# A change to a kernel

A Trainium2 kernel in raw Bass. Each change is traced through the code before it is run; then its result is given, and at the end why.

## The inputs

From the reference program:

~~~python
D_MODEL = 1024
BATCH = 1
SEQ = 256
DEPTH = 1
GRID_W = 64
CTX_LEN = 256
HEAD_DIM = 64
ROPE_THETA = 10000.0
NORM_EPS = 1e-6
Q_BLOCK = 128
DIFF_HEADS = 4
DIFF_V_DIM = 2 * HEAD_DIM
DIFF_WIDTH = DIFF_HEADS * DIFF_V_DIM
GQA_Q_HEADS = 8
GQA_KV_HEADS = 2
GQA_GROUP = GQA_Q_HEADS // GQA_KV_HEADS
GQA_WIDTH = GQA_Q_HEADS * HEAD_DIM
MIX_WIDTH = DIFF_WIDTH + GQA_WIDTH
GQA_KV_WIDTH = GQA_KV_HEADS * HEAD_DIM
IN_COLS = 3 * DIFF_WIDTH + GQA_WIDTH + 2 * GQA_KV_WIDTH
_IN_SPLITS = (DIFF_WIDTH, 2 * DIFF_WIDTH, 3 * DIFF_WIDTH,
              3 * DIFF_WIDTH + GQA_WIDTH, 3 * DIFF_WIDTH + GQA_WIDTH + GQA_KV_WIDTH)
PEER_HEADS = 8
PEER_N_KEYS = 128
PEER_N_EXPERTS = PEER_N_KEYS * PEER_N_KEYS
PEER_QUERY_DIM = 256
PEER_HALF = PEER_QUERY_DIM // 2
PEER_TOPK = 16
PEER_CHUNK = 128
DEPTH_2 = 2
MIX_WIDTH_2 = D_MODEL
FOURIER_WIDTH = MIX_WIDTH_2 // 2
N_HEADS = (MIX_WIDTH_2 - FOURIER_WIDTH) // HEAD_DIM
N_KV_HEADS = 2
KV_GROUP = N_HEADS // N_KV_HEADS
BLOCK = 128
def setup_inputs(seed=0):
    out = dict(first_inputs(seed))
    for name, value in second_inputs(seed + 1).items():
        if name != "x":
            out[name + "_2"] = value
    return out
def setup_inputs(seed=0):
    import zlib
    import numpy as np
    out = dict(_drawn_inputs(seed))
    spreads = {}
    factors = {'norm1_g': 8.0,
     'norm2_g': 8.0,
     'diff_lq1': 8.0,
     'diff_lq2': 3.224,
     'diff_subln_g': 7.713,
     'gqa_q_norm_g': 8.0,
     'gqa_k_norm_g': 8.0,
     'peer_wq': 3.511,
     'peer_subkeys': 3.488,
     'peer_u': 3.946,
     'peer_v': 3.521,
     'norm1_2': 3.694,
     'b_fourier_2': 3.774,
     'q_norm_2': 8.0,
     'k_norm_2': 8.0,
     'sink_2': 8.0,
     'g_fourier_out_2': 6.167,
     'g_attn_out_2': 5.327,
     'norm2_2': 5.524,
     'conv_b_2': 5.462}
    for name, (base, spread) in spreads.items():
        noise = np.random.default_rng([zlib.crc32(name.encode()), seed]).standard_normal(out[name].shape)
        drawn = base * np.exp(spread * noise) if base else spread * noise
        out[name] = __import__('jax').numpy.asarray(drawn.astype(out[name].dtype))
    for name, factor in factors.items():
        out[name] = (out[name] * factor).astype(out[name].dtype)
    return out
~~~

## The kernel

This version passes the check below. Parts that the changes do not touch are left out, as marked.

~~~python
from contextlib import ExitStack
import numpy as np
import concourse.bass as bass
from concourse import mybir
F32 = mybir.dt.float32
F32R = mybir.dt.float32r
U32 = mybir.dt.uint32
ALU = mybir.AluOpType
ACT = mybir.ActivationFunctionType
AX = mybir.AxisListType
P = 128
D = 1024
S = 256
NC = S // P
KD = D // P
# ... lines 16 to 21 left out
PH = 8
TOPK = 16
NKEY = 128
# ... lines 25 to 29 left out
RING = 4
SLOT = 4096
MOD_A = 4
MOD_B = 6
MOD_C = 2
IN1 = 5
OUT1 = 2
OUT_AT = MOD_A + IN1 + MOD_B
B1_SLOTS = OUT_AT + OUT1 + MOD_C
MODS = MOD_A + MOD_B + MOD_C
# ... lines 40 to 47 left out
assert LSLOTS % RING == 0
# ... lines 49 to 55 left out
def slot_end(j):
    return sum(n for i, n in SPLIT if i <= j)
P_O, P_UP, P_DOWN = slot_end(2), slot_end(6), slot_end(6 + UP)
# ... lines 59 to 66 stand in the diff
LPAR = dict(n1=8, n2=8, qn=64, kn=64, sink=8, gmix=8, bf=512, conv=FT * 8)
def offsets(widths):
    out, at = {}, 0
# ... lines 70 to 83 left out
class Chain:
    def __init__(self, eng, sem, passed):
        self.eng, self.sem, self.passed, self.base, self.n = eng, sem, passed, 0, 0
    def run(self, ins, settle=False):
        ins.then_inc(self.sem, 1)
        self.n += 1
        self.eng.wait_ge(self.sem, self.base + self.n)
        if settle:
            self.eng.sem_inc(self.passed, 1)
    def enter(self, var, per):
        self.start, self.per = self.base + self.n, per
        self.base, self.n = self.start + var * per, 0
# ... lines 96 to 102 stand in the diff
        def sem(name):
            return stack.enter_context(nc.semaphore(name))
        ring = sb("ring", [P, RING, SLOT])
        with nc.sbuf_tensor("arena", [P, 82 * 256], F32) as arena, nc.sbuf_tensor("hT", [P, KD, S], F32) as hT, \
                nc.sbuf_tensor("skb", [P, 2 * PH * NKEY], F32) as skb, nc.sbuf_tensor("wqb", [P, KD, 256], F32) as wqb:
            pass
        arena_r = sb("arena_r", [P, 82 * 256], F32R)
        hH = sb("hH", [P, KD, S], F32R)
        skb_r = sb("skb_r", [P, 2 * PH * NKEY], F32R)
        wqb_r = sb("wqb_r", [P, KD * 256], F32R)
        sil4 = sb("sil4", [P, KD, 4], F32R)
        xr = sb("xr", [P, NC, D])
        cst = sb("cst", [P, CW])
        lps = sb("lps", [P, LAYERS, LW])
# ... lines 117 to 124 stand in the diff
        ps = stack.enter_context(nc.psum_tensor("ps", [P, 8, 512], F32))
        def area(kb, *shape, of=arena):
            n = int(np.prod(shape))
            a = of[:, kb * 256:kb * 256 + n]
            if len(shape) == 2:
                return a.rearrange("p (a b) -> p a b", a=shape[0])
            if len(shape) == 3:
                return a.rearrange("p (a b c) -> p a b c", a=shape[0], b=shape[1])
            return a
# ... lines 134 to 139 left out
        ident = con("ident")
# ... lines 141 to 170 left out
        oL = area(0, KD, S, of=arena_r)
        wHo = [area(kb, PIECE, of=arena_r) for kb in (8, 22, 32)]
        wLo = [area(kb, PIECE, of=arena_r) for kb in (12, 26, 36)]
# ... lines 174 to 188 stand in the diff
        kraw2 = area(16, NC, 128)
        qrow2 = area(17, NC, 512)
        krow2 = area(21, NC, 128)
# ... lines 192 to 213 left out
        junk = area(28, D)
# ... lines 215 to 219 left out
        ss = small(32)
# ... lines 221 to 233 left out
        prob = sb("prob", [P, 2, TOPK])
        dots = sb("dots", [P, 2, TOPK])
        gel = sb("gel", [P, 2, TOPK])
        wts = sb("wts", [P, 2, TOPK])
        pz = sb("pz", [P, 2, 4])
# ... lines 239 to 241 left out
        pick = sb("pick", [P, 2, TOPK])
# ... lines 243 to 251 left out
        slot_in = [sem(f"slot_in{i}") for i in range(RING)]
        act_step, dve_step, passed, pool_passed = sem("act_step"), sem("dve_step"), sem("passed"), sem("pool_passed")
        fills = sem("fills")
        silu_exp, silu_ready = sem("silu_exp"), sem("silu_ready")
        mod_used, modrow_out, modcol_done, mod_out, modA_ready = (sem(n) for n in (
            "mod_used", "modrow_out", "modcol_done", "mod_out", "modA_ready"))
# ... lines 258 to 267 left out
        pt_done, pt_act, pt_dve, pv_done, pv_out = (sem(n) for n in ("pt_done", "pt_act", "pt_dve", "pv_done", "pv_out"))
        gd_ready, gb_done, gb_out = sem("gd_ready"), sem("gb_done"), sem("gb_out")
        o_tile, o_hi, o_lo = sem("o_tile"), sem("o_hi"), sem("o_lo")
# ... lines 271 to 281 stand in the diff
        l_rows, lproj_out, l_qk = (sem(n) for n in ("l_rows", "lproj_out", "l_qk"))
        w_hi, w_lo, piece_used = sem("w_hi"), sem("w_lo"), sem("piece_used")
        stile_done, hi_out, lo_out = sem("stile_done"), sem("hi_out"), sem("lo_out")
# ... lines 285 to 291 left out
        block = stack.enter_context(nc.Block())
        def slot(n):
            return ring[:, n % RING, :].rearrange("p (k n) -> p k n", k=KD)
        def lslot(j):
            return ring[:, (B1_SLOTS + j) % RING, :]
        def wait_slot(eng, n):
            eng.wait_ge(slot_in[n % RING], 16 * (n // RING + 1))
        def wait_lslot(eng, l, j):
            n = B1_SLOTS + j
            eng.wait_ge(slot_in[n % RING], l * (16 * LSLOTS // RING) + 16 * (n // RING + 1))
# ... lines 302 to 312 left out
        def leave(eng, ops, g0, parity, off=0):
            for i, parts in enumerate(ops):
# ... lines 315 to 318 left out
                for dst, lo, hi, scale, bias in parts:
                    src = ps[:, g % TB, lo:hi]
                    if parity == 0:
                        if bias is not None:
                            last = nc.scalar.activation(dst, src, ACT.Identity, bias=bias, scale=scale)
                        elif scale is not None:
                            last = nc.scalar.activation(dst, src, ACT.Copy, scale=scale)
                        else:
                            last = nc.scalar.activation(dst, src, ACT.Copy)
                    elif bias is not None:
                        last = nc.vector.tensor_scalar(dst, src, scale, bias, ALU.mult, ALU.add)
                    elif scale is not None:
                        last = nc.vector.tensor_scalar(dst, src, scale, None, ALU.mult)
                    else:
                        last = nc.vector.tensor_copy(dst, src)
                last.then_inc(tile_act if parity == 0 else tile_dve, 1)
# ... lines 335 to 341 stand in the diff
            for p in pieces:
                if p >= 4 * MOD_B:
                    continue
                if p % 4 == 0:
                    wait_slot(act, MOD_A + IN1 + p // 4)
                if p >= PIECES:
                    act.wait_ge(m_used, p - PIECES + 1)
                nc.scalar.activation(wHm[p % PIECES], mod_raw(p), ACT.Copy).then_inc(m_hi, 1)
        def mod_rest(dve, *pieces):
            for p in pieces:
                if p >= 4 * MOD_B:
# ... lines 353 to 356 left out
        def row_tiles(rows, n=NC):
            return [[rows[:, j, k * P:(k + 1) * P] for j in range(n)] for k in range(KD)]
# ... lines 359 to 364 left out
        def in_high(act, *pieces):
            for p in pieces:
                b, q = IN_AT[p]
                if q == 0:
                    wait_slot(act, MOD_A + b)
                if p >= PIECES:
                    act.wait_ge(in_used, p - PIECES + 1)
                nc.scalar.activation(wH1[p % PIECES], in_raw(p), ACT.Copy).then_inc(in_hi, 1)
# ... lines 373 to 382 left out
        def out_high(act, *pieces):
            for p in pieces:
# ... lines 385 to 388 left out
                nc.scalar.activation(wHo[p % PIECES], out_raw(p), ACT.Copy).then_inc(wo_hi, 1)
        def out_rest(dve, *pieces):
            for p in pieces:
                dve.wait_ge(wo_hi, p + 1)
                nc.vector.tensor_tensor(wLo[p % PIECES], out_raw(p), wHo[p % PIECES].bitcast(F32), ALU.subtract)\
                    .then_inc(wo_lo, 1)
# ... lines 395 to 404 left out
        def weight_high(act, l, *pieces):
            for p in pieces:
# ... lines 407 to 411 left out
                nc.scalar.activation(wH[p % PIECES], piece_raw(p), ACT.Copy).then_inc(w_hi, 1)
# ... lines 413 to 417 left out
        def tiles_high(act, l, g0, dst, gain):
            for k in range(KD):
                act.wait_ge(stile_done, l * S_TILES + g0 + k + 1)
                nc.scalar.activation(dst[:, k, :], ps[:, k % TB, 0:S], ACT.Copy, scale=gain[:, k:k + 1]).then_inc(hi_out, 1)
# ... lines 422 to 428 left out
        def act_pt(act, m):
# ... lines 430 to 432 left out
            nc.scalar.activation(PT[:, m % 2, 0, :], ps[:, 4, :], ACT.Copy).then_inc(pt_act, 1)
# ... lines 434 to 454 left out
        def _(sp):
            head = CO["lam"][0]
            sp.dma_start(cst[:, 0:head], const[:, 0:head]).then_inc(const_in, 16)
            def b1_used(n):
                if n < MOD_A:
                    sp.wait_ge(mod_used, n + 1)
                elif n < MOD_A + IN1:
                    sp.wait_ge(in_lo, in_end(n - MOD_A))
                elif n < OUT_AT:
                    sp.wait_ge(m_lo, 4 * (n - MOD_A - IN1 + 1))
                else:
                    sp.wait_ge(wo_lo, 4 * (n - OUT_AT + 1))
            def l_used(l, j):
                if j == 3:
                    sp.wait_ge(yt_done, l * 4 + 4)
                elif j == 4:
                    sp.wait_ge(l_yf, l * 2 + 2)
                else:
                    sp.wait_ge(w_lo, l * PL + slot_end(j))
            def load_layer(l, j):
                n = B1_SLOTS + j
                w = 2048 if j in HALF_SLOTS else SLOT
                src = lw[l, j, :, 0:w] if isinstance(l, int) else \
                    lw[bass.ds(l, 1), j, :, 0:w].rearrange("a p n -> (a p) n")
                sp.dma_start(ring[:, n % RING, 0:w], src).then_inc(slot_in[n % RING], 16)
            for n in range(B1_SLOTS):
                if n >= RING:
                    b1_used(n - RING)
                w = 2048 if n == MOD_A + 1 else SLOT
                sp.dma_start(ring[:, n % RING, 0:w], b1w[n, :, 0:w]).then_inc(slot_in[n % RING], 16)
                if n == 1:
                    sp.dma_start(ctxr, ctx.rearrange("(c p) d -> p c d", p=P)).then_inc(ctx_in, 16)
                    sp.dma_start(xr[:, :, :], x.rearrange("(c p) d -> p c d", p=P)).then_inc(x_in, 16)
                if n == 3:
                    sp.dma_start(cst[:, head:CW], const[:, head:CW]).then_inc(const2_in, 16)
            sp.dma_start(lps[:, :, :], lpar.rearrange("l p n -> p l n")).then_inc(lpar_in, 16)
            sp.wait_ge(modcol_done, MOD_A + MOD_B)
            sp.dma_start(wqb[:, :, :], wq[0, :, :].rearrange("p (k n) -> p k n", k=KD)).then_inc(wq_in, 16)
            sp.wait_ge(in_used, IP)
            sp.dma_start(skb[:, :], sk).then_inc(sk_in, 16)
            with sp.Fori(1, PH) as h:
# ... lines 496 to 505 stand in the diff
                    l_used(l, j - RING)
                    load_layer(l, j)
                for j in range(RING):
                    l_used(l, LSLOTS - RING + j)
                    load_layer(l + 1, j)
            for j in range(RING, LSLOTS):
                l_used(LAYERS - 1, j - RING)
                load_layer(LAYERS - 1, j)
            sp.wait_ge(l_x, LAYERS + 1)
            sp.dma_start(out.rearrange("(c p) d -> p c d", p=P), xr[:, :, :]).then_inc(out_done, 16)
            sp.wait_ge(out_done, 16)
        @block.gpsimd
# ... lines 518 to 556 stand in the diff
            def mod_rows(i, bank):
                n = i if i < MOD_A else i + IN1 + OUT1
                wait_slot(pe, n)
# ... lines 560 to 562 left out
                last.then_inc(mod_used, 1)
# ... lines 564 to 572 left out
            def mod_cols(i, bank):
                pe.wait_ge(modrow_out, i + 1)
                for jj in range(4):
                    last = nc.tensor.matmul(ps[:, bank, 2 * jj:2 * jj + 2], mod_row(i)[:, jj * P:(jj + 1) * P],
                                            con("sum4")[0:4, :] if mod_split(i) else ident[0:2, 0:2], start=True, stop=True)
                last.then_inc(modcol_done, 1)
# ... lines 579 to 587 left out
            pe.wait_ge(mod_out, MOD_A - 2)
# ... lines 589 to 596 left out
            pe.wait_ge(mod_out, MOD_A)
# ... lines 598 to 703 left out
            for p in range(4 * OUT1):
# ... lines 705 to 707 left out
                pe.wait_ge(wo_lo, p + 1)
# ... lines 709 to 724 left out
            def keys(h):
                pe.wait_ge(wq_in, 16 * h + 16)
                for s in range(2):
                    for k in range(KD):
                        last = nc.tensor.matmul(ps[:, 0, s * S:(s + 1) * S], wqb[:, k, s * P:(s + 1) * P], hT[:, k, :],
# ... lines 730 to 732 left out
                if not (isinstance(h, int) and h == 0):
                    pe.wait_ge(topk_read, 2 * h)
                for c in range(NC):
                    for s in range(2):
                        at = (2 * c + s) * NKEY
                        key = skT[:, 2 * h + s, :] if isinstance(h, int) else \
                            skT[:, bass.ds(2 * h + s, 1), :].rearrange("p a n -> p (a n)")
                        last = nc.tensor.matmul(ps[:, 1, at:at + NKEY], qTs[:, s, c * P:(c + 1) * P], key,
                                                start=True, stop=True)
# ... lines 742 to 754 stand in the diff
                    pe.wait_ge(row_out, t - 1)
                for k in range(4):
                    last = nc.tensor.transpose(ps[:, 2 + t % 2, k * P:(k + 1) * P],
                                               hT[:, 4 * (t % 2) + k, (t // 2) * P:(t // 2 + 1) * P], ident)
# ... lines 759 to 765 left out
            for i in range(MOD_A + MOD_B, MODS):
                mod_rows(i, 2)
                mod_cols(i, 3 - i % 2)
            with pe.Fori(0, PH - 2) as i:
                experts(i * 2, 0)
                experts(i * 2 + 1, 1)
# ... lines 772 to 783 stand in the diff
                off = l * (L_TILES // 2)
                def drained(g):
                    pe.wait_ge(tile_act, off + (T_BASE + g) // 2)
# ... lines 787 to 791 left out
                def split_tiles(g0, rows, halves=1):
                    for k in range(KD):
# ... lines 794 to 796 left out
                        for c in range(NC):
                            last = nc.tensor.matmul(ps[:, k % TB, c * P:(c + 1) * P], rows[:, c, k * P:(k + 1) * P],
                                                    scale_diag[:, halves * c + k * halves // KD, :], start=True, stop=True)
                        last.then_inc(stile_done, 1)
                def products(p, triples):
                    pe.wait_ge(w_lo, l * PL + p + 1)
                    for dst, ah, al, cols_, first, end in triples:
                        nc.tensor.matmul(dst, ah, wH[p % PIECES][:, cols_], start=first, stop=False, skip_group_check=True)
                        nc.tensor.matmul(dst, ah, wL[p % PIECES][:, cols_], start=False, stop=False, skip_group_check=True)
                        last = nc.tensor.matmul(dst, al, wH[p % PIECES][:, cols_], start=False, stop=end,
                                                skip_group_check=True)
                    last.then_inc(piece_used, 1)
# ... lines 809 to 918 left out
                for k in range(FT):
                    pe.wait_ge(act_ready, l * FT + k + 1)
                    products(P_DOWN + k, [
                        (ps[:, 4 + 2 * n + c, :], actH[:, k, c * P:(c + 1) * P], actL[:, k, c * P:(c + 1) * P],
                         slice(n * 512, (n + 1) * 512), k == 0, k == FT - 1) for c in range(NC) for n in range(2)])
                pe.wait_ge(dn_out, 4 * l + 4)
        @block.scalar
        def _(act):
            chain = Chain(act, act_step, passed)
            act.wait_ge(const_in, 16)
            nc.scalar.activation(silu, con("c2").rearrange("p (k v) -> p k v", v=2), ACT.Exp, scale=-1.0)\
# ... lines 930 to 938 stand in the diff
                nc.scalar.activation(root[:, 0:n], inv[:, 0:n], ACT.Sqrt).then_inc(root_done, 1)
            def mod_row_out(i, bank):
                if mod_split(i):
# ... lines 942 to 948 stand in the diff
            squares(ctxr, ss, 0)
            act.wait_ge(x_in, 16)
            squares(xr, ss, 2)
            act.sem_inc(sq_done, 1)
            roots(4, 1)
            for i in range(MOD_A):
# ... lines 955 to 957 left out
            for k in range(KD):
                act.wait_ge(n1_done, k + 1)
                for v in range(2):
                    half = slice((1 - v) * S, (2 - v) * S)
                    last = nc.scalar.activation(hH1[:, k, half], ps[:, k % TB, half], ACT.Identity,
                                                bias=modc[:, k, v:v + 1], scale=scA[:, k, v:v + 1])
                last.then_inc(n1_hi, 1)
            in_high(act, 1, 2, 3, 4, 5, 6)
            def rows_out(b, j):
                src = ps[:, IN_BANK[b] + j, :]
                if b == 0:
                    nc.scalar.activation(krow[:, j, 0:512], src, ACT.Copy).then_inc(proj_act, 1)
                elif b == 1:
                    nc.scalar.activation(gkraw[:, j, :], src[:, 0:128], ACT.Copy)
                    nc.scalar.activation(vrow[:, j, 512:640], src[:, 128:256], ACT.Copy).then_inc(proj_act, 1)
                elif b == 2:
                    nc.scalar.activation(gqraw[:, j - 2, :], src, ACT.Copy).then_inc(proj_act, 1)
                else:
                    nc.scalar.activation(vrow[:, j, 0:512], src, ACT.Copy).then_inc(proj_act, 1)
# ... lines 977 to 988 left out
            nc.scalar.activation(sqq, gqraw, ACT.Square).then_inc(sq_done, 1)
# ... lines 990 to 1002 left out
            for m, (c, t) in enumerate(units()):
# ... lines 1004 to 1006 left out
                for s in range(2):
                    nc.scalar.activation(E[:, m % 2, s, :], ps[:, 2 * (m % 2) + s, :], ACT.Exp,
                                         bias=nmx[:, m % 2, s:s + 1], scale=HD ** -0.5,
                                         accum_out=zs[:, m % 2, s:s + 1]).then_inc(exp_done, 1)
# ... lines 1011 to 1018 left out
            nc.scalar.activation(E[:, 0, :, :], orow[:, :, 0:512], ACT.Square).then_inc(sq_done, 1)
# ... lines 1020 to 1022 left out
            for k in range(KD):
                act.wait_ge(o_tile, k + 1)
                src = ps[:, k % TB, 0:S]
                if k < DIFF:
                    ins = nc.scalar.activation(oH[:, k, :], src, ACT.Copy, scale=con("subg"))
                else:
                    ins = nc.scalar.activation(oH[:, k, :], src, ACT.Copy)
                ins.then_inc(o_hi, 1)
            out_high(act, *range(2, 4 * OUT1))
            act.wait_ge(wo_out, 3)
            squares(xr, ss, 0, 1)
            act.sem_inc(sq_done, 1)
            roots(2, 4)
            leave(act, ops_norm2(), T_NORM2, 0)
            def query_out(h):
                act.wait_ge(q_done, h + 1)
                if not (isinstance(h, int) and h == 0):
                    act.wait_ge(s_done, h)
                nc.scalar.activation(qTs[:, :, :], ps[:, 0, :].rearrange("p (s n) -> p s n", s=2), ACT.Copy)\
                    .then_inc(q_out, 1)
            def softmax(n, c):
# ... lines 1044 to 1058 stand in the diff
                nc.scalar.activation(hrow[:, t // 2, (t % 2) * 512:(t % 2) * 512 + 512], ps[:, 2 + t % 2, :], ACT.Copy)\
                    .then_inc(row_out, 1)
            query_out(1)
            mod_row_out(MOD_A + MOD_B, 2)
# ... lines 1063 to 1089 stand in the diff
                off = l * (L_TILES // 2)
                chain.enter(l, 9)
                table(ACT.Sqrt)
                act.wait_ge(l_x, l + 1)
                squares(xr, ss, 0, 1)
                act.sem_inc(sq_done, 1)
# ... lines 1096 to 1100 left out
                for b in range(3):
# ... lines 1102 to 1104 left out
                    for c in range(NC):
                        src = ps[:, 4 + (2 * b + c) % 4, :]
                        if b == 0:
                            nc.scalar.activation(qraw2[:, c, :], src, ACT.Copy).then_inc(lproj_out, 1)
                        elif b == 1:
                            nc.scalar.activation(kraw2[:, c, :], src[:, 0:128], ACT.Copy)
                            nc.scalar.activation(vrow2[:, c, :], src[:, 128:256], ACT.Copy).then_inc(lproj_out, 1)
                        else:
                            nc.scalar.activation(urow[:, c, :], src, ACT.Copy).then_inc(lproj_out, 1)
                    if b == 1:
                        act.wait_ge(lproj_out, l * 6 + 4)
                        nc.scalar.activation(sqk2, kraw2, ACT.Square)
                        nc.scalar.activation(sqq2, qraw2, ACT.Square).then_inc(sq_done, 1)
# ... lines 1118 to 1120 left out
                def mix_square(c, half):
                    return nc.scalar.activation(junk_l, mixr[:, c, half * 512:(half + 1) * 512], ACT.Square,
                                                accum_out=ss[:, 2 * c + half:2 * c + half + 1])
                leave(act, ops_at(), T_BASE + L_AT, 0, off)
                leave(act, ops_lqk(), T_BASE + L_QK, 0, off)
                for m in range(8):
# ... lines 1127 to 1135 left out
                    if m < 4:
                        act.wait_ge(yt_done, l * 4 + m + 1)
                        nc.scalar.activation(yT[:, m, :], ps[:, 5, 0:S], ACT.Copy).then_inc(yt_out, 1)
# ... lines 1139 to 1143 left out
                    nc.scalar.activation(PT2[:, m % 2, :], ps[:, 6 + m % 2, :], ACT.Copy).then_inc(l_pto, 1)
# ... lines 1145 to 1159 left out
                act.sem_inc(sq_done, 1)
# ... lines 1161 to 1170 left out
                def act_high(ft):
                    act.wait_ge(act_prod, l * FT + ft + 1)
                    nc.scalar.activation(actH[:, ft, :], sig[:, ft % 2, :], ACT.Copy).then_inc(act_hi, 1)
# ... lines 1174 to 1193 left out
        def _(dve):
# ... lines 1195 to 1197 left out
            def variance(n, width):
                run(V.tensor_scalar(mean[:, 0:n], ss[:, 0:n], 1.0 / width, EPS, ALU.mult, ALU.add))
                V.reciprocal(inv[:, 0:n], mean[:, 0:n]).then_inc(var_ready, 1)
            def newton(n, call):
# ... lines 1202 to 1204 left out
                run(V.tensor_scalar(tmp[:, 0:n], tmp[:, 0:n], -0.5, 1.5, ALU.mult, ALU.add))
                run(V.tensor_tensor(rstd[:, 0:n], root[:, 0:n], tmp[:, 0:n], ALU.mult))
            def rotate(dst, src, cos, sin, nh, parts, t):
# ... lines 1208 to 1219 left out
                else:
                    s3 = src.rearrange("p (h s d) -> p h s d", s=2, d=half)
                    d3 = t[1][:, 0:w].rearrange("p (h s d) -> p h s d", s=2, d=half)
                    n3 = sin.rearrange("p (s d) -> p s d", s=2)
                    for s in range(2):
# ... lines 1225 to 1232 stand in the diff
            run(V.reciprocal(silu, silu))
            V.tensor_tensor(sil2, silu, con("c2").rearrange("p (k v) -> p k v", v=2), ALU.mult).then_inc(silu_ready, 1)
            dve.wait_ge(silu_ready, 1)
# ... lines 1236 to 1239 left out
            variance(4, D)
            newton(4, 1)
            for j in range(4):
                src = ctxr[:, j, :] if j < 2 else xr[:, j - 2, :]
# ... lines 1244 to 1246 left out
            def mod_bias(i, bank):
                dve.wait_ge(modcol_done, i + 1)
                V.tensor_tensor(modc[:, 4 * i:4 * i + 4, :], ps[:, bank, 0:8].rearrange("p (j v) -> p j v", v=2),
                                bm[:, 4 * i:4 * i + 4, :], ALU.add).then_inc(mod_out, 1)
            for i in range(MOD_A):
                mod_bias(i, 6 + i % 2)
            dve.wait_ge(mod_out, MOD_A)
            run(V.tensor_scalar(scA, modc[:, 8:16, :], 1.0, None, ALU.add))
# ... lines 1255 to 1270 left out
            V.reduce_sum(lam[:, 2:4], hot[:, 0:128].rearrange("p (a b) -> p a b", a=2), axis=AX.X).then_inc(lam_sum, 1)
# ... lines 1272 to 1290 left out
            dve.sem_inc(qk_ready, 1)
# ... lines 1292 to 1301 left out
            def attn_probs(m):
# ... lines 1303 to 1315 left out
                else:
                    dve.sem_inc(probs_ready, 1)
# ... lines 1318 to 1350 left out
            dve.wait_ge(mod_out, MOD_A + MOD_B)
# ... lines 1352 to 1369 left out
            for k in range(KD):
                dve.wait_ge(o_hi, k + 1)
                src, high = ps[:, k % TB, 0:S], oH[:, k, :].bitcast(F32)
                if k < DIFF:
                    ins = V.scalar_tensor_tensor(oL[:, k, :], src, con("subg"), high, ALU.mult, ALU.subtract)
                else:
                    ins = V.tensor_tensor(oL[:, k, :], src, high, ALU.subtract)
                ins.then_inc(o_lo, 1)
# ... lines 1378 to 1382 left out
            def gated(row, banks, call0):
                for i, (c, n, bank) in enumerate(banks):
# ... lines 1385 to 1387 left out
                    V.tensor_tensor(dst, dst, t, ALU.add).then_inc(wo_out, 1)
# ... lines 1389 to 1408 left out
            def topk(n, h, c):
                dve.wait_ge(s_done, h + 1)
                dve.sem_inc(passed, 1)
                for s in range(2):
                    top16(sval[:, s, :], sidx[:, s, :], ps[:, 1, (2 * c + s) * NKEY:(2 * c + s + 1) * NKEY])
                dve.sem_inc(topk_read, 1)
                c3 = cand.rearrange("p (a b) -> p a b", a=TOPK)
                run(V.tensor_tensor(c3, sval[:, 0, :].unsqueeze(2).broadcast_to([P, TOPK, TOPK]),
                                    sval[:, 1, :].unsqueeze(1).broadcast_to([P, TOPK, TOPK]), ALU.add), settle=True)
                top16(best[:, c, :], pos[:, 0, :], cand)
                V.tensor_scalar(pz[:, c, 0:1], best[:, c, 0:1], -1.0, None, ALU.mult).then_inc(best_ready, 1)
# ... lines 1420 to 1423 left out
                h3 = hot.rearrange("p (k a) -> p k a", a=TOPK)
                h4 = hot.rearrange("p (s k a) -> p s k a", s=2, a=TOPK)
                run(V.tensor_tensor(h3, posf[:, :, :].rearrange("p s k -> p (s k)").unsqueeze(2).broadcast_to([P, 32, TOPK]),
# ... lines 1427 to 1480 stand in the diff
            variance(2, D)
            newton(2, 5)
            for c in range(NC):
                run(V.scalar_tensor_tensor(xr[:, c, :], xr[:, c, :], rstd[:, c:c + 1], con("fg"), ALU.mult, ALU.mult))
# ... lines 1485 to 1488 left out
            dve.sem_inc(l_x, 1)
            with dve.Fori(0, LAYERS) as l:
                off = l * (L_TILES // 2)
                chain.enter(l, LAYER_STEPS)
                def normed(call):
                    square_of_chunk1()
                    if call == 6:
                        V.tensor_copy(lp[:, :], lps[:, bass.ds(l, 1), :].rearrange("p a n -> p (a n)")).then_inc(l_par, 1)
                    dve.wait_ge(sq_done, l * 4 + call)
                    variance(2, D)
                    newton(2, l * 4 + call)
                    for c in range(NC):
                        last = V.tensor_scalar(scale_diag[:, c, :], ident, rstd[:, c:c + 1], None, ALU.mult)
# ... lines 1502 to 1525 left out
                def lrows(m):
# ... lines 1527 to 1532 left out
                    if m in (4, 6):
                        n = m // 2 - 2
                        dve.wait_ge(l_yf, 2 * l + n + 1)
                        V.tensor_tensor(mixr[:, n, 0:512], ps[:, 5, :], lpv("bf"), ALU.add).then_inc(l_yfo, 1)
# ... lines 1537 to 1573 left out
                for i in range(4):
# ... lines 1575 to 1577 left out
                    V.tensor_tensor(dst, dst, ps[:, 4 + i, :], ALU.add).then_inc(l_oo, 1)
# ... lines 1579 to 1592 left out
                for ft in range(FT):
                    for t in range(2):
# ... lines 1595 to 1599 left out
                        V.scalar_tensor_tensor(cx[:, 0:S - 1], hx[:, 1:S], cv[:, ft, 4 * t + 2:4 * t + 3], cx[:, 0:S - 1],
                                               ALU.mult, ALU.add).then_inc(up_conv, 1)
# ... lines 1602 to 1612 left out
                for i in range(4):
                    dst = xr[:, i % 2, (i // 2) * 512:(i // 2 + 1) * 512]
                    V.tensor_tensor(dst, dst, ps[:, 4 + i, :], ALU.add).then_inc(dn_out, 1)
                dve.wait_ge(dn_out, 4 * l + 4)
                dve.sem_inc(l_x, 1)
# ... lines 1618 to 1634 left out
def kernel(**inp):
# ... lines 1636 to 1642 left out
    def rows(vec):
# ... lines 1644 to 1661 left out
    const = dict(
        ident=np.eye(P, dtype=np.float32),
# ... lines 1664 to 1672 left out
    const = np.ascontiguousarray(np.concatenate([const[n] for n in CONST], axis=1))
# ... lines 1674 to 1678 left out
    b1w = np.stack([slot_of(m) for m in mods[:MOD_A] + [ktiles(parts[n]) for n in ("dk", "kv", "gq", "dv", "dq")]
                    + mods[MOD_A:MOD_A + MOD_B] + [ktiles(wout[:, i * 512:(i + 1) * 512]) for i in range(OUT1)]
                    + mods[MOD_A + MOD_B:]])
    wq = np.stack([ktiles(a["peer_wq"][0][:, h * 256:(h + 1) * 256]) for h in range(PH)])
    sk = np.ascontiguousarray(a["peer_subkeys"][0].reshape(2 * PH, NKEY, P).transpose(2, 0, 1).reshape(P, -1))
    lw, lpar = [], []
    for l in range(LAYERS):
        w2 = a["w_in_2"][l]
        wo = a["w_o_2"][l]
        wo = np.concatenate([wo[0:FW], swap_heads(wo[FW:], 0)], axis=0)
        up, down = a["w_up_2"][l], a["w_down_2"][l]
        s = [ktiles(swap_heads(w2[:, FW:FW + 512], 1)), ktiles(w2[:, FW + 512:]), ktiles(w2[:, 0:FW])]
        s.append(np.concatenate([ktiles(cd), ktiles(-sd)], axis=1))
        s.append(ktiles(a["w_fourier_2"][l]))
        s += [ktiles(wo[:, i * 512:(i + 1) * 512]) for i in range(2)]
        for j in range(UP):
            s.append(np.concatenate([ktiles(up[:, at:at + P]) for i in range(2) for at in
                                     (j * 256 + i * P, FF + j * 256 + i * P)], axis=1))
        s += [ktiles(down[j * 512:(j + 1) * 512]) for j in range(DOWN)]
        lw.append(np.stack([slot_of(m) for m in s]))
        cw, cb = a["conv_w_2"][l], a["conv_b_2"][l]
        taps = np.concatenate([cw, cb[None]], axis=0).reshape(4, 2, FT, P).transpose(3, 2, 1, 0).reshape(P, -1)
        lpar.append(np.concatenate([
            cols(a["norm1_2"][l]), cols(a["norm2_2"][l]), rows(a["q_norm_2"][l]), rows(a["k_norm_2"][l]),
            rows(swap_heads(a["sink_2"][l], 0)),
# ... lines 1704 to 1710 stand in the diff
    out = nc.dram_tensor("out_x", (S, D), F32, kind="ExternalOutput").ap()
    program(nc, *args, out)
    r = run_bass_kernel_spmd(nc, [arrays], core_ids=[0])
    return r.results[0]["out_x"].reshape(1, S, D)
~~~

## The check

Each version is built for the chip and then run in the instruction-level simulator with its race detector on. The run must end, and the outputs must be finite and agree with the reference within bounds. A version can fail by a data race, a semaphore race, a deadlock, NaN or inf, wrong values, a read of memory that it has not written, or a refusal by the build. The simulator fills memory that was never written with NaN and refuses most reads of bytes that still belong to an earlier tile.

## Change 1, to the kernel above

~~~diff
--- before.py
+++ after.py
@@ -59,8 +59,8 @@
 assert PL % PIECES == 0
 S_NORM1, S_MIX, S_NORM2 = 0, 8, 16
 S_TILES = 24
-UR = 8
-VR = 8
+NS = 16
+GROUP = 4
 STAGES = NC * PH
 CONST = dict(ident=128, c2=16, bmod=48, n1g=8, n2g=8, subg=1, lam=256, gqn=64, gkn=64,
              cos1=128, sin1=128, cos2=128, sin2=128, iota=16, mask=512, dfts=1024, fg=1024, sum4=2)
@@ -96,7 +96,7 @@
     def leave(self, trips):
         assert self.n == self.per, f"{self.n} steps, {self.per} declared"
         self.base, self.n = self.start + trips * self.per, 0
-def program(nc, x, ctx, const, lpar, b1w, wq, sk, u, v, lw, out):
+def program(nc, x, ctx, const, lpar, b1w, wq, sk, uv, lw, out):
     with ExitStack() as stack:
         def sb(name, shape, dt=F32):
             return stack.enter_context(nc.sbuf_tensor(name, shape, dt))
@@ -117,8 +117,7 @@
         lp = sb("lp", [P, LW])
         modrow = wqb[:, 0:4, :].rearrange("p a b -> p (a b)").rearrange("p (a b) -> p a b", a=2)
         sm = sb("sm", [P, 512])
-        ids_u = sb("ids_u", [P, 2, TOPK], U32)
-        ids_v = sb("ids_v", [P, 2, TOPK], U32)
+        ids = sb("ids", [P, 2, TOPK], U32)
         pos = sb("pos", [P, 2, TOPK], U32)
         sidx = sb("sidx", [P, 2, TOPK], U32)
         wk = sb("wk", [P, 2 * P])
@@ -174,15 +173,17 @@
         g1b = area(68, D)
         diag1 = area(72, 8, P)
         xn2 = area(0, NC, D)
-        row_ring = [ring[:, (B1_SLOTS + i) % RING, j * D:(j + 1) * D] for i in range(RING) for j in range(SLOT // D)]
-        urows, vrows = row_ring[0:UR], row_ring[UR:UR + VR]
-        diag = area(58, 4, P)
-        qTs = area(60, 2, S)
+        pairs_at = [ring[:, (B1_SLOTS + i) % RING, j * 2 * D:(j + 1) * 2 * D] for i in range(RING) for j in range(2)] \
+            + [area(8 * i, 2 * D) for i in range(NS - 2 * RING)]
+        urows, vrows = [a[:, 0:D] for a in pairs_at], [a[:, D:2 * D] for a in pairs_at]
         hrow = area(64, NC, D)
-        modrow_c = area(0, 2, 512)
+        diag = area(72, 4, P)
+        qTs = area(74, 2, S)
+        modrow_c = area(80, 512)
         skT = skb[:, :].rearrange("p (h n) -> p h n", n=NKEY)
-        g2b = area(0, D)
-        diag2 = area(4, 8, P)
+        g2b = wqb[:, 0:4, :].rearrange("p a b -> p (a b)")
+        diag2 = wqb[:, 4:8, :].rearrange("p a b -> p (a b)").rearrange("p (a b) -> p a b", a=8)
+        junk_h = hrow[:, 0, :]
         scale_diag = area(16, 4, P)
         urow = area(8, NC, FW)
         qraw2 = area(12, NC, 512)
@@ -271,11 +272,10 @@
         wo_hi, wo_lo, wo_used, wo_out = sem("wo_hi"), sem("wo_lo"), sem("wo_used"), sem("wo_out")
         row_done, row_out = sem("row_done"), sem("row_out")
         q_done, q_out, s_done, topk_read = sem("q_done"), sem("q_out"), sem("s_done"), sem("topk_read")
-        idu_ready, idv_ready = sem("idu_ready"), sem("idv_ready")
+        ids_ready = sem("ids_ready")
         best_ready, prob_done = sem("best_ready"), sem("prob_done")
-        u_in = [sem(f"u_in{i}") for i in range(UR)]
-        v_in = [sem(f"v_in{i}") for i in range(VR)]
-        u_free, v_free = sem("u_free"), sem("v_free")
+        pair_in = [sem(f"pair_in{i}") for i in range(NS)]
+        pair_free = sem("pair_free")
         dots_ready, gelu_done, w_ready = sem("dots_ready"), sem("gelu_done"), sem("w_ready")
         diag_ready = sem("diag_ready")
         x_final = sem("x_final")
@@ -335,7 +335,9 @@
         def mod_split(i):
             return MOD_A <= i < MOD_A + MOD_B
         def mod_row(i):
-            return (modrow if i < MOD_A + MOD_B else modrow_c)[0:4 if mod_split(i) else 2, i % 2, :]
+            if i >= MOD_A + MOD_B:
+                return modrow_c[0:2, :]
+            return modrow[0:4 if mod_split(i) else 2, i % 2, :]
         def mod_raw(p):
             return ring[:, (MOD_A + IN1 + p // 4) % RING, (p % 4) * PIECE:(p % 4 + 1) * PIECE]
         def mod_high(act, *pieces):
@@ -496,10 +498,8 @@
                 sp.wait_ge(q_done, h)
                 sp.dma_start(wqb[:, :, :], wq[bass.ds(h, 1), :, :].rearrange("a p (k n) -> (a p) k n", k=KD))\
                     .then_inc(wq_in, 16)
-            sp.wait_ge(v_free, 16 * STAGES + VR - 8)
             for j in range(RING):
-                if j == 2:
-                    sp.wait_ge(v_free, 16 * STAGES + VR)
+                sp.wait_ge(pair_free, NS + TOPK * (STAGES - 1) + 2 * j + 2)
                 load_layer(0, j)
             with sp.Fori(0, LAYERS - 1) as l:
                 for j in range(RING, LSLOTS):
@@ -518,39 +518,29 @@
         def _(pool):
             nc.gpsimd.memset(zero, 0.0).then_inc(fills, 1)
             nc.gpsimd.memset(ones, 1.0).then_inc(fills, 1)
-            def gather_u(n, c, k):
-                pool.wait_ge(u_free, 16 * n + k + 1)
+            def gather(n, c, k):
+                pool.wait_ge(pair_free, TOPK * n + k + 1)
                 pool.sem_inc(pool_passed, 1)
-                pool.indirect_dma_start(urows[k % UR], None, u,
-                                        bass.IndirectOffsetOnAxis(ap=ids_u[:, c, k:k + 1], axis=0))\
-                    .then_inc(u_in[k % UR], 16)
-            def gather_v(n, c, k):
-                pool.wait_ge(v_free, 16 * n + k + 1)
+                pool.indirect_dma_start(pairs_at[k], None, uv,
+                                        bass.IndirectOffsetOnAxis(ap=ids[:, c, k:k + 1], axis=0))\
+                    .then_inc(pair_in[k], 16)
+            def stage(n, c):
+                pool.wait_ge(ids_ready, n + 1)
                 pool.sem_inc(pool_passed, 1)
-                pool.indirect_dma_start(vrows[k % VR], None, v,
-                                        bass.IndirectOffsetOnAxis(ap=ids_v[:, c, k:k + 1], axis=0))\
-                    .then_inc(v_in[k % VR], 16)
-            def stage(n, c, with_u=True, with_v=True):
-                if with_u:
-                    pool.wait_ge(idu_ready, n + 1)
+                for k in range(TOPK):
+                    gather(n, c, k)
+            pool.wait_ge(wo_lo, 4 * OUT1)
+            pool.wait_ge(ids_ready, 1)
+            pool.sem_inc(pool_passed, 1)
+            for k in range(TOPK):
+                if k == 4:
+                    pool.wait_ge(mod_used, MOD_A + MOD_C)
                     pool.sem_inc(pool_passed, 1)
-                for k in range(TOPK):
-                    if with_u:
-                        gather_u(n, c, k)
-                    if with_v:
-                        if k == 0:
-                            pool.wait_ge(idv_ready, n)
-                            pool.sem_inc(pool_passed, 1)
-                        gather_v(n - 1, 1 - c, k)
-            pool.wait_ge(wo_lo, 4 * OUT1)
-            stage(0, 0, with_v=False)
-            pool.wait_ge(mod_used, MOD_A + MOD_C)
-            pool.sem_inc(pool_passed, 1)
-            with pool.Fori(0, PH - 1) as i:
+                gather(0, 0, k)
+            stage(1, 1)
+            with pool.Fori(1, PH) as i:
+                stage(i * 2, 0)
                 stage(i * 2 + 1, 1)
-                stage(i * 2 + 2, 0)
-            stage(STAGES - 1, 1)
-            stage(STAGES, 0, with_u=False)
         @block.tensor
         def _(pe):
             pe.wait_ge(const_in, 16)
@@ -742,13 +732,12 @@
                 last.then_inc(s_done, 1)
             def experts(n, c, close=False):
                 for k in range(TOPK):
-                    pe.wait_ge(diag_ready, 16 * n + k + 1)
-                    pe.wait_ge(v_in[k % VR], 32 * n + 16 * (k // VR) + 16)
+                    pe.wait_ge(diag_ready, TOPK * n + k + 1)
                     for b in range(2):
                         last = nc.tensor.matmul(ps[:, 4 + 2 * c + b, :], diag[:, k % 4, :],
-                                                vrows[k % VR][:, b * 512:(b + 1) * 512], start=False,
+                                                vrows[k][:, b * 512:(b + 1) * 512], start=False,
                                                 stop=(close and k == TOPK - 1), skip_group_check=True)
-                    last.then_inc(v_free, 1)
+                    last.then_inc(pair_free, 1)
             keys(0)
             for t in range(4):
                 if t >= 2:
@@ -772,12 +761,12 @@
                 keys(i + 2)
             experts(STAGES - 4, 0)
             experts(STAGES - 3, 1)
+            experts(STAGES - 2, 0, close=True)
             pe.wait_ge(gd_ready, 2)
             for k in range(8):
                 last = nc.tensor.matmul(ps[:, 2 + k // 4, (k % 4) * P:(k % 4 + 1) * P], ones, diag2[:, k, :],
                                         start=True, stop=True)
             last.then_inc(gb_done, 1)
-            experts(STAGES - 2, 0, close=True)
             experts(STAGES - 1, 1, close=True)
             pe.wait_ge(gb_out, 2)
             with pe.Fori(0, LAYERS) as l:
@@ -930,9 +919,9 @@
                 .then_inc(silu_exp, 1)
             def table(func):
                 chain.run(nc.scalar.activation(unused, con("ident")[:, 0:1], func))
-            def squares(rows, acc, j0, n=NC):
+            def squares(rows, acc, j0, n=NC, waste=junk):
                 for j in range(n):
-                    ins = nc.scalar.activation(junk, rows[:, j, :], ACT.Square, accum_out=acc[:, j0 + j:j0 + j + 1])
+                    ins = nc.scalar.activation(waste, rows[:, j, :], ACT.Square, accum_out=acc[:, j0 + j:j0 + j + 1])
                     chain.run(ins)
             def roots(n, call):
                 act.wait_ge(var_ready, call)
@@ -942,7 +931,9 @@
                     act.wait_ge(m_used, 4 * (i - MOD_A + 1))
                 else:
                     act.wait_ge(mod_used, i + 1 if i < MOD_A else i + 1 - MOD_B)
-                if i >= 2:
+                if i >= MOD_A + MOD_B:
+                    act.wait_ge(modcol_done, i)
+                elif i >= 2:
                     act.wait_ge(modcol_done, i - 1)
                 nc.scalar.activation(mod_row(i), ps[0:4 if mod_split(i) else 2, bank, :], ACT.Copy).then_inc(modrow_out, 1)
             act.wait_ge(ctx_in, 16)
@@ -1044,15 +1035,16 @@
                 act.wait_ge(best_ready, n + 1)
                 nc.scalar.activation(prob[:, c, :], best[:, c, :], ACT.Exp, bias=pz[:, c, 0:1],
                                      accum_out=pz[:, c, 1:2]).then_inc(prob_done, 1)
-            def gelu(n, c):
-                act.wait_ge(dots_ready, n + 1)
-                nc.scalar.activation(gel[:, c, :], dots[:, c, :], ACT.Gelu).then_inc(gelu_done, 1)
-            def diagonals(n, c):
-                act.wait_ge(w_ready, n + 1)
-                for k in range(TOPK):
-                    act.wait_ge(v_free, 16 * n + k - 3 + VR)
-                    nc.scalar.activation(diag[:, k % 4, :], ident, ACT.Copy, scale=wts[:, c, k:k + 1])\
-                        .then_inc(diag_ready, 1)
+            def experts(n, c):
+                for g in range(TOPK // GROUP):
+                    act.wait_ge(dots_ready, TOPK * n + GROUP * (g + 1))
+                    part = slice(GROUP * g, GROUP * (g + 1))
+                    nc.scalar.activation(gel[:, c, part], dots[:, c, part], ACT.Gelu).then_inc(gelu_done, 1)
+                    act.wait_ge(w_ready, (TOPK // GROUP) * n + g + 1)
+                    for k in range(GROUP * g, GROUP * (g + 1)):
+                        act.wait_ge(pair_free, TOPK * n + k - 3 + NS)
+                        nc.scalar.activation(diag[:, k % 4, :], ident, ACT.Copy, scale=wts[:, c, k:k + 1])\
+                            .then_inc(diag_ready, 1)
             query_out(0)
             for t in range(4):
                 act.wait_ge(row_done, t + 1)
@@ -1063,27 +1055,21 @@
             softmax(0, 0)
             mod_row_out(MOD_A + MOD_B + 1, 2)
             softmax(1, 1)
-            gelu(0, 0)
+            experts(0, 0)
             with act.Fori(0, PH - 2) as i:
                 softmax(i * 2 + 2, 0)
-                diagonals(i * 2, 0)
-                gelu(i * 2 + 1, 1)
+                experts(i * 2 + 1, 1)
+                query_out(i + 2)
                 softmax(i * 2 + 3, 1)
-                diagonals(i * 2 + 1, 1)
-                query_out(i + 2)
-                gelu(i * 2 + 2, 0)
+                experts(i * 2 + 2, 0)
             softmax(STAGES - 2, 0)
-            diagonals(STAGES - 4, 0)
-            gelu(STAGES - 3, 1)
+            experts(STAGES - 3, 1)
             softmax(STAGES - 1, 1)
-            diagonals(STAGES - 3, 1)
-            gelu(STAGES - 2, 0)
-            diagonals(STAGES - 2, 0)
-            gelu(STAGES - 1, 1)
-            diagonals(STAGES - 1, 1)
+            experts(STAGES - 2, 0)
+            experts(STAGES - 1, 1)
             table(ACT.Sqrt)
             act.wait_ge(wo_out, 6)
-            squares(xr, ss, 0, 1)
+            squares(xr, ss, 0, 1, waste=junk_h)
             act.sem_inc(sq_done, 1)
             roots(2, 5)
             with act.Fori(0, LAYERS) as l:
@@ -1225,8 +1211,7 @@
                         run(V.tensor_tensor(d3[:, :, s, :], s3[:, :, 1 - s, :],
                                             n3[:, s, :].unsqueeze(1).broadcast_to([P, nh, half]), ALU.mult))
                 return V.tensor_tensor(dst, t[0][:, 0:w], t[1][:, 0:w], ALU.add)
-            dve.sem_inc(u_free, UR)
-            dve.sem_inc(v_free, VR)
+            dve.sem_inc(pair_free, NS)
             dve.wait_ge(silu_exp, 1)
             dve.wait_ge(const_in, 16)
             run(V.tensor_scalar(silu, silu, 1.0, None, ALU.add))
@@ -1427,54 +1412,49 @@
                                     con("iota").unsqueeze(1).broadcast_to([P, 32, TOPK]), ALU.is_equal))
                 run(V.tensor_tensor(h4, h4, sif[:, :, :].unsqueeze(2).broadcast_to([P, 2, TOPK, TOPK]), ALU.mult))
                 run(V.tensor_reduce(pick[:, :, :].rearrange("p s k -> p (s k)"), h3, AX.X, ALU.add))
-                V.scalar_tensor_tensor(ids_u[:, c, :], pick[:, 0, :], float(NKEY), pick[:, 1, :], ALU.mult, ALU.add)\
-                    .then_inc(idu_ready, 1)
+                V.scalar_tensor_tensor(ids[:, c, :], pick[:, 0, :], float(NKEY), pick[:, 1, :], ALU.mult, ALU.add)\
+                    .then_inc(ids_ready, 1)
+            def weights(n, c, g):
+                part = slice(GROUP * g, GROUP * (g + 1))
+                dve.wait_ge(gelu_done, (TOPK // GROUP) * n + g + 1)
+                V.scalar_tensor_tensor(wts[:, c, part], prob[:, c, part], pz[:, c, 2:3], gel[:, c, part],
+                                       ALU.mult, ALU.mult).then_inc(w_ready, 1)
             def products(n, c):
-                for k in range(TOPK):
-                    dve.wait_ge(u_in[k % UR], 32 * n + 16 * (k // UR) + 16)
-                    V.tensor_tensor_reduce(out=urows[k % UR], in0=urows[k % UR], in1=hrow[:, c, :],
-                                           scale=1.0, scalar=0.0, op0=ALU.mult, op1=ALU.add,
-                                           accum_out=dots[:, c, k:k + 1]).then_inc(u_free, 1)
-                    if k == 12:
-                        dve.wait_ge(idu_ready, n + 1)
-                        if not (isinstance(n, int) and n < 2):
-                            dve.wait_ge(v_free, 16 * (n - 1) + VR)
-                        V.tensor_copy(ids_v[:, c, :], ids_u[:, c, :]).then_inc(idv_ready, 1)
-                dve.wait_ge(u_free, 16 * n + 16 + UR)
-                dve.sem_inc(dots_ready, 1)
-            def weights(n, c):
-                dve.wait_ge(prob_done, n + 1)
-                run(V.reciprocal(pz[:, c, 2:3], pz[:, c, 1:2]))
-                dve.wait_ge(gelu_done, n + 1)
-                V.scalar_tensor_tensor(wts[:, c, :], prob[:, c, :], pz[:, c, 2:3], gel[:, c, :], ALU.mult, ALU.mult)\
-                    .then_inc(w_ready, 1)
+                for g in range(TOPK // GROUP):
+                    for k in range(GROUP * g, GROUP * (g + 1)):
+                        dve.wait_ge(pair_in[k], 16 * n + 16)
+                        V.tensor_tensor_reduce(out=urows[k], in0=urows[k], in1=hrow[:, c, :],
+                                               scale=1.0, scalar=0.0, op0=ALU.mult, op1=ALU.add,
+                                               accum_out=dots[:, c, k:k + 1]).then_inc(dots_ready, 1)
+                    if g == 0:
+                        dve.wait_ge(prob_done, n + 1)
+                        run(V.reciprocal(pz[:, c, 2:3], pz[:, c, 1:2]))
+                    else:
+                        weights(n, c, g - 1)
+                weights(n, c, TOPK // GROUP - 1)
             topk(0, 0, 0)
             topk(1, 0, 1)
             dve.wait_ge(row_out, 4)
-            products(0, 0)
-            weights(0, 0)
             for i in range(MOD_A + MOD_B, MODS):
                 mod_bias(i, 3 - i % 2)
+            products(0, 0)
             with dve.Fori(0, PH - 1) as i:
                 chain.enter(i, 2 * (4 * 3 + 1 + 7 + 1))
                 topk(i * 2 + 2, i + 1, 0)
                 products(i * 2 + 1, 1)
-                weights(i * 2 + 1, 1)
                 topk(i * 2 + 3, i + 1, 1)
                 products(i * 2 + 2, 0)
-                weights(i * 2 + 2, 0)
                 chain.leave(PH - 1)
             dve.wait_ge(mod_out, MODS)
             for k in range(8):
                 last = V.tensor_scalar(diag2[:, k, :], ident, modc[:, 40 + k, 0:1], None, ALU.mult)
             last.then_inc(gd_ready, 1)
             products(STAGES - 1, 1)
-            weights(STAGES - 1, 1)
             dve.wait_ge(gb_done, 2)
             V.tensor_copy(g2b.rearrange("p (b n) -> p b n", b=2), ps[:, 2:4, :]).then_inc(gb_out, 1)
             dve.wait_ge(gb_out, 2)
             for c in range(NC):
-                dve.wait_ge(v_free, 16 * (STAGES - 1 + c) + VR)
+                dve.wait_ge(pair_free, NS + TOPK * (STAGES - 1 + c))
                 gated(g2b, [(c, n, 4 + 2 * c + n) for n in range(2)], 4 + 2 * c)
             square_of_chunk1()
             dve.wait_ge(sq_done, 5)
@@ -1704,7 +1684,7 @@
             cols(np.concatenate([a["g_fourier_out_2"][l], swap_heads(a["g_attn_out_2"][l], 0)])),
             rows(a["b_fourier_2"][l]), taps], axis=1))
     arrays = dict(x=a["x"][0], ctx=a["ctx"][0], const=const, lpar=np.stack(lpar), b1w=b1w, wq=wq, sk=sk,
-                  u=a["peer_u"][0], v=a["peer_v"][0], lw=np.stack(lw))
+                  uv=np.concatenate([a["peer_u"][0], a["peer_v"][0]], axis=1), lw=np.stack(lw))
     nc = bacc.Bacc("TRN2", target_bir_lowering=False, num_devices=1)
     arrays = {f"in_{n}": np.ascontiguousarray(w) for n, w in arrays.items()}
     args = [nc.dram_tensor(n, w.shape, mybir.dt.from_np(w.dtype), kind="ExternalInput").ap() for n, w in arrays.items()]
~~~

### Trace

1. The hunks in order.
 - Constants: `UR`, `VR` go; `NS = 16`, `GROUP = 4` arrive.
 - Signature: `u, v` become `uv`.
 - Tensors: `ids_u`, `ids_v` become `ids`.
 - Layout: `pairs_at` is 8 half slots of `ring` plus 8 arena areas; `diag` moves to 72, `qTs` to 74, `modrow_c` to 80 as one row; `g2b`, `diag2` move to `wqb`; `junk_h` is new.
 - Semaphores: `ids_ready`, `pair_in[16]`, `pair_free`.
 - `mod_row`: single buffer for i >= 10.
 - SP: waits before `load_layer(0, j)`.
 - Pool: one gather per expert.
 - PE: no DMA wait; `experts(14)` moves ahead of the `diag2` matmuls.
 - ACT: `waste`, a `modcol_done` wait, and `experts` in groups of four, reordered.
 - DVE: `pair_free` seed, `weights` by group inside `products`, `mod_bias` earlier, final waits.
 - Host: `uv` is concatenated on axis 1.

2. Space. `area(8 * i, 2 * D)` with i = 0..7 covers units 0..64. `hrow` is 64..72, `diag` 72..74 (512 elements), `qTs` 74..76, `modrow_c` 80..82, exactly the arena's end. `wqb[:, 0:4, :]` and `wqb[:, 4:8, :]` hold 1024 elements each, as `g2b` and 8x128 need. Nothing overlaps among these.

3. Are the ring halves free at the first gather? `B1_SLOTS` = 4+5+6+2+2 = 19, so pairs 0..3 lie in slots 3 and 0, last loaded as n = 15 and 16 (output weights). `pool.wait_ge(wo_lo, 4 * OUT1)` covers their reads. Pairs 4..7 lie in slots 1 and 2, loads 17 and 18; the wait at `k == 4` on `mod_used` 6 = 4+2 covers them.

4. Are arena units 0..64 free? They held, among others, `xn2`, `oL`, `wHo`, `wLo`, `junk`. The pool waits `ids_ready` 1, which follows `topk(0,0,0)`, which waits `s_done` 1 from `keys(0)`. PE has then finished the output products and the transposes of `xn2`, and matmuls complete in program order. ACT's squares into `junk` precede `roots(2, 4)` and hence norm2. The places of `hot`, `cand` and the `t` of `gated` are left out; nothing printed puts them in the arena.

5. Moved buffers. `qTs` and `diag` cover old `diag1` (72..76). `query_out(0)` waits `q_done` 1, issued by PE after its read of `diag1`. `modrow_c` is single: for i = 11 ACT waits `modcol_done` 11, so `mod_cols(10)` has read the row; for i = 10 it waits 10, already reached.

6. Gather recycling. DVE seeds `pair_free` with 16. Stage 0, k = 0 waits 1; stage 1, k = 0 waits 17, which is one PE increment; stage 15, k = 15 waits 256 = 16+240, the end of stage 14. Each `pair_in[k]` has one DMA in flight, and DVE waits 16, 32, ..., 256. Partial DMA counts cannot mix, since stage n+1 is issued only after PE used stage n of that pair.

7. PE lost its `v_in` wait. Does anything else order the V half? One DMA brings both halves. DVE waits `pair_in[k]`, increments `dots_ready`; ACT waits `TOPK * n + GROUP * (g + 1)`, then `gelu_done`, DVE `w_ready`, ACT `diag_ready`, PE. That chain covers every k of the group. The DVE write lands in `urows[k]`, disjoint from `vrows[k]`.

8. `ids[:, c, :]` is rewritten by `topk(n+2)`. DVE ran `products(n, c)` before it, with all 16 `pair_in` waits of stage n, so no gather still reads indices. `best` and `pz` are guarded by `prob_done` n+1 in the same `products`. `prob` is overwritten only after `best_ready` n+3, which follows the last weights.

9. Small tiles by group. `dots` of stage n+2 follows DVE's four `gelu_done` waits of stage n. `gel` follows ACT's four `w_ready` waits. `wts` of n+2 follows `gelu_done` of n+2, issued by ACT after its diagonals of n. For `diag[k % 4]`, ACT waits 16n+k-3+16: with n = 0, k = 3 gives 16, k = 4 gives 17, so PE has finished index 0. Counts are exact.

10. Deadlock at the start. DVE: `topk(0)`, `topk(1)`, `mod_bias(10, 11)`, `products(0)`. The bias needs `modcol_done` 12, hence ACT's `mod_row_out(11)` after `softmax(0,0)`, which needs only `best_ready` 1. PE then reaches `experts(0,0)`, so ACT's k = 4 wait for 17 is met.

11. Middle, i = 2. ACT: `softmax(6)`, `experts(5)`, `query_out(4)`, `softmax(7)`, `experts(6)`. DVE: `topk(6)`, `products(5)`, `topk(7)`, `products(6)`. PE: `experts(4)`, `experts(5)`, `keys(4)`, then `experts(6)`. `keys(4)` needs `topk_read` 8, that is `topk(7)`, which needs `s_done` 4 from `keys(3)`. `query_out(4)` needs only the first half of `keys(4)`. Is `query_out` ahead of `softmax(7)` harmful? Its inputs do not depend on that softmax, so no cycle forms.

12. End. PE loops to i = 5 (stages 0..11, keys 2..7), then 12, 13, 14, `gd_ready` 2, 15. DVE writes `diag2` after `products(14)`, whose weights need ACT `experts(14)`, whose waits need PE `experts(14)`. PE now runs that stage before waiting `gd_ready`, so the order resolves; the old order would have cycled. `wqb` is free because `topk(14)` waited `s_done` 8, after `keys(7)`. Banks 2 and 3 were read by `mod_bias` long before.

13. Chunk 0 finish. DVE waits 16+240 = 256, stage 14's end, while PE may still read pairs for stage 15. ACT then squares into `junk_h` = `hrow[:, 0, :]`, last read in `products(14)`; the old `junk` at 28 would have hit pair 11. DVE's waste for `square_of_chunk1` and `t` are unseen. Chunk 1 waits 272. SP waits 256+2j+2, exactly pairs 2j and 2j+1 in slot (19+j)%4.

14. Chain count. `chain.enter` declares 42 per trip; each `products` now makes one `run` (the reciprocal) where `weights` made it before, two per trip. The assertion holds. The reciprocal precedes `weights` g = 0 and is settled by its `run`.

15. Host. `uv` is 16384 by 2048 with U first, matching `a[:, 0:D]` and `a[:, D:2 * D]`; the argument order in `arrays` matches the signature. Sixteen `pair_in` semaphores replace 8+8.

16. The riskiest new access is the PE read of `vrows[k]` with no DMA wait, closed by `dve.wait_ge(pair_in[k], 16 * n + 16)` and the chain through `diag_ready`. The remaining doubt is the placement of unseen temporaries against pairs in the arena or `junk_h`. No printed line gives a fault, so a pass is forecast.

Verdict before the run: it passes the check (chance of passing: 80 in 100).

### Result

The version passed the check. It also gave the right result on a Trainium2 chip.

## Why change 1 passed

A near version deadlocked:

~~~text
DeadlockException: Deadlock detected!
simulate(): machine quiescent with 46 timeline(s) still parked — deadlock:
  core 0 I-109: parked on SemWait { wait: SyncWait { sync_type: semaphore, id: 189, ant_name: Some("pair_free"), wait_mode: sem_ge_imm, wait_value: Some(258), wait_reg: None }, receive_overhead_ns: 0 }
  core 0 I-2252: parked on SemWait { wait: SyncWait { sync_type: semaphore, id: 154, ant_name: Some("gd_ready"), wait_mode: sem_ge_imm, wait_value: Some(2), wait_reg: None }, receive_overhead_ns: 29 }
[cut]
~~~

From that version to this one:

~~~diff
--- before.py
+++ after.py
@@ -762,4 +762,5 @@
             experts(STAGES - 4, 0)
             experts(STAGES - 3, 1)
+            experts(STAGES - 2, 0, close=True)
             pe.wait_ge(gd_ready, 2)
             for k in range(8):
@@ -767,5 +768,4 @@
                                         start=True, stop=True)
             last.then_inc(gb_done, 1)
-            experts(STAGES - 2, 0, close=True)
             experts(STAGES - 1, 1, close=True)
             pe.wait_ge(gb_out, 2)
~~~

The riskiest place is the order around `pe.wait_ge(gd_ready, 2)`. DVE now runs `weights` inside `products`. It therefore reaches the `diag2` writes and their `gd_ready` increment only after `products(14)`, which waits for `gelu_done` of every group of stage 14. ACT's `experts(14)` issues those GELUs interleaved with diagonals that wait `pair_free, TOPK * n + k - 3 + NS`. For k = 4 that is 224+4-3+16 = 241, the first PE increment of stage 14. PE must run stage 14 before it waits for `gd_ready`, and `experts(STAGES - 2, 0, close=True)` stands above that wait.

In the near version it stood below. `pair_free` then stops at 16+14·16 = 240 and ACT stops at 241. The group-1 GELU has been issued, but group 2 has not. DVE likely stops at `gelu_done` 4·14+2+1 = 59 (the printed part of the message does not name it). The message shows a wait for `gd_ready` 2, which in the printed code is PE's. It also names a wait for `pair_free` 258, which is SP's `NS + TOPK * (STAGES - 1) + 2 * j + 2` at j = 0, a victim of the stall.

The rule comes from the code: engines wait on each other's counts in queue order, and no cycle may form. The earlier kernel ran `weights` after `products` and issued each stage's GELU before its diagonals, so its order around `gd_ready` was safe.

The trace in hindsight. The forecast was right. Step 12 decided it: it saw that `products(14)` needs ACT, ACT needs PE's `experts(14)`, and that "the old order would have cycled", which is the near version's deadlock. Recounted: 42 chain steps, `ids_ready` 1, `topk_read` 8, waits 17, 256 and 258, pair 11 at units 24..32. Steps 4 and 13 leave `hot`, `cand` and the `t` of `gated` open, since their lines are left out; the clean simulator run speaks against an overlap there, and the chip run gave the right result. Step 16 names the PE read of `vrows[k]` as riskiest, though the order of step 12 was the tighter place.

To carry over. When work that needs another engine's output in groups moves inside an earlier routine, follow each one-off wait near the loop's end (here `gd_ready`) back through every engine, and check that the waiting engine has already issued the stage that the increment depends on.
